# A change to a kernel

A Trainium2 kernel in Tile. Each change is traced through the code before it is run; then its result is given, and at the end why.

## The inputs

From the reference program:

~~~python
D_MODEL = 2048
BATCH = 1
SEQ = 256
DEPTH = 2
CHUNK = 64
HG_HEADS = 6
HG_DK = 128
HG_DV = 128
HG_W = HG_HEADS * HG_DV
S5_GROUP_CH = 16
S5_W = 512
S5_GROUPS = S5_W // S5_GROUP_CH
S5_STATE = 64
RET_HEADS = 6
RET_DK = 64
RET_DV = 128
RET_W = RET_HEADS * RET_DV
D_MIX = HG_W + S5_W + RET_W
IN_SIZES = (HG_W, HG_W, HG_W, HG_W,
            S5_W,
            RET_HEADS * RET_DK, RET_HEADS * RET_DK,
            RET_W, RET_W)
N_IN = sum(IN_SIZES)
D_FF = 5632
CONV_W = 3
NORM_EPS = 1e-6
ROPE_BASE = 10000.0
kernel_name = "hymba_style_hgrn2_s5_retention_convffn"
_drawn_inputs = setup_inputs
def setup_inputs(seed: int = 0) -> dict:
    key = jax.random.key(seed)
    ks = jax.random.split(key, 24)
    f32 = jnp.float32
    nrm = lambda k, s, sc: jax.random.normal(k, s, f32) * sc
    gain = lambda k, s: 1.0 + 0.02 * jax.random.normal(k, s, f32)
    n = jnp.arange(S5_STATE, dtype=f32)
    return {
        "x": jax.random.normal(ks[0], (BATCH, SEQ, D_MODEL), f32),
        "w_in": nrm(ks[1], (DEPTH, D_MODEL, N_IN), D_MODEL ** -0.5),
        "w_out": nrm(ks[2], (DEPTH, D_MIX, D_MODEL), D_MIX ** -0.5),
        "mix_beta": gain(ks[3], (DEPTH, D_MIX)),
        "hg_lb_logits": jax.random.normal(ks[4], (DEPTH, HG_HEADS * HG_DK), f32),
        "hg_onorm": gain(ks[5], (DEPTH, HG_DV)),
        "s5_lam_re": -0.5 + 0.01 * jax.random.normal(ks[6], (DEPTH, S5_GROUPS, S5_STATE), f32),
        "s5_lam_im": math.pi * n + 0.01 * jax.random.normal(ks[7], (DEPTH, S5_GROUPS, S5_STATE), f32),
        "s5_log_dt": jax.random.uniform(ks[8], (DEPTH, S5_GROUPS), f32, math.log(1e-3), math.log(1e-1)),
        "s5_b_re": nrm(ks[9], (DEPTH, S5_GROUPS, S5_STATE, S5_GROUP_CH), (2 * S5_GROUP_CH) ** -0.5),
        "s5_b_im": nrm(ks[10], (DEPTH, S5_GROUPS, S5_STATE, S5_GROUP_CH), (2 * S5_GROUP_CH) ** -0.5),
        "s5_c_re": nrm(ks[11], (DEPTH, S5_GROUPS, S5_GROUP_CH, S5_STATE), S5_STATE ** -0.5),
        "s5_c_im": nrm(ks[12], (DEPTH, S5_GROUPS, S5_GROUP_CH, S5_STATE), S5_STATE ** -0.5),
        "s5_d": jax.random.normal(ks[13], (DEPTH, S5_W), f32),
        "s5_w_glu": nrm(ks[14], (DEPTH, S5_W, S5_W), S5_W ** -0.5),
        "s5_b_glu": nrm(ks[15], (DEPTH, S5_W), 0.01),
        "ffn_w_up": nrm(ks[16], (DEPTH, D_MODEL, 2 * D_FF), D_MODEL ** -0.5),
        "ffn_conv_w": nrm(ks[17], (DEPTH, CONV_W, 2 * D_FF), CONV_W ** -0.5),
        "ffn_conv_b": nrm(ks[18], (DEPTH, 2 * D_FF), 0.01),
        "ffn_w_down": nrm(ks[19], (DEPTH, D_FF, D_MODEL), D_FF ** -0.5),
        "g_pre_mix": gain(ks[20], (DEPTH, D_MODEL)),
        "g_post_mix": gain(ks[21], (DEPTH, D_MODEL)),
        "g_pre_ffn": gain(ks[22], (DEPTH, D_MODEL)),
        "g_post_ffn": gain(ks[23], (DEPTH, D_MODEL)),
    }
def setup_inputs(seed=0):
    import zlib
    import numpy as np
    out = dict(_drawn_inputs(seed))
    spreads = {}
    factors = {'hg_onorm': 3.337,
     's5_lam_re': 200.0,
     's5_c_re': 120.44,
     's5_b_glu': 64.0,
     'ffn_conv_b': 4.397,
     'g_post_ffn': 3.132,
     's5_lam_im': 41.512,
     's5_log_dt': 42.768,
     's5_b_re': 57.544,
     's5_b_im': 59.712,
     's5_c_im': 64.0}
    for name, (base, spread) in spreads.items():
        noise = np.random.default_rng([zlib.crc32(name.encode()), seed]).standard_normal(out[name].shape)
        drawn = base * np.exp(spread * noise) if base else spread * noise
        out[name] = __import__('jax').numpy.asarray(drawn.astype(out[name].dtype))
    for name, factor in factors.items():
        out[name] = (out[name] * factor).astype(out[name].dtype)
    return out
~~~

## The kernel

This version passes the check below. Parts that the changes do not touch are left out, as marked.

~~~python
import math
from contextlib import ExitStack
import concourse.bass as bass
import concourse.tile as tile
from concourse import mybir
from concourse._compat import with_exitstack
F32 = mybir.dt.float32
F32R = mybir.dt.float32r
I32 = mybir.dt.int32
U8 = mybir.dt.uint8
AF = mybir.ActivationFunctionType
ALU = mybir.AluOpType
MULT, ADD, SUB = ALU.mult, ALU.add, ALU.subtract
P = 128
T = 256
D = 2048
KD = D // P
HEADS = 6
SW = 512
FF = 5632
KF = FF // P
EPS = 1e-6
DEBUG = False
LV = [1, 2, 4, 8, 16, 32, 64]
C_HQ, C_HF, C_HI, C_HG, C_SU, C_RQ, C_RK, C_RV, C_RG = 0, 768, 1536, 2304, 3072, 3584, 3968, 4352, 5120
PK = {}
_o = 0
for _n, _w in (
    ("gpre", 16), ("gpost", 16), ("fpre", 16), ("fpost", 16), ("beta", 16), ("onorm", 1), ("s5d", 4),
    ("bglu", 4), ("cw0", 88), ("cw1", 88), ("cw2", 88), ("cb", 88), ("lre", 16), ("lim", 16), ("ldt", 16), ("lb", 6),
):
    PK[_n] = (_o, _w)
    _o += _w
NPK = _o
CS = {}
_o = 0
for _n, _w in (("ident", 128), ("rot", 128), ("cos", 256), ("sin", 256), ("causal", 256), ("lmask", 448),
               ("gneg", 12), ("gpos", 12), ("gpos2", 12)):
    CS[_n] = (_o, _w)
    _o += _w
NCS = _o
class Group:
    def __init__(self, kind, w, runs, c0, width, xop, evac, pre=None, kouter=False):
        self.kind, self.w, self.c0, self.width, self.xop, self.evac = kind, w, c0, width, xop, evac
        self.pre = pre or {}
        self.nt = width // P if kind == "cm" else 2
        self.ps = None
        self.wide = False
        self.chunks = [Chunk(self, ks, i) for i, ks in enumerate(runs)]
        self.chunks[-1].last = True
class Chunk:
    def __init__(self, g, ks, i):
        self.g, self.ks, self.i, self.last = g, ks, i, False
        self.raw = None
        self.early = False
        self.parts = []
@with_exitstack
def trunk_kernel(ctx, tc, x, w_in, w_out, w_glu, w_up, w_down, pk, s5bc, cst, out, depth=2):
    nc = tc.nc
    V, S, PE, G = nc.vector, nc.scalar, nc.tensor, nc.gpsimd
    const = ctx.enter_context(tc.tile_pool(name="const", bufs=1))
    xp = ctx.enter_context(tc.tile_pool(name="xp", bufs=1))
    hp = ctx.enter_context(tc.tile_pool(name="hp", bufs=8))
    rawp = ctx.enter_context(tc.tile_pool(name="rawp", bufs=3))
    wp = ctx.enter_context(tc.tile_pool(name="wp", bufs=4))
    kp = ctx.enter_context(tc.tile_pool(name="kp", bufs=19))
    sm = ctx.enter_context(tc.tile_pool(name="sm", bufs=2))
    mp = ctx.enter_context(tc.tile_pool(name="mp", bufs=4, space=bass.MemoryType.PSUM))
    sp = ctx.enter_context(tc.tile_pool(name="sp", bufs=3, space=bass.MemoryType.PSUM))
    nb = ctx.enter_context(tc.tile_pool(name="nb", bufs=1, space=bass.MemoryType.PSUM))
    cnt = [0]
    def nm(s):
        cnt[0] += 1
        return f"{s}{cnt[0]}"
    def k4(dt=F32):
        return kp.tile([P, 1024], dt, tag="k", name=nm("k"))
    def spt():
        return sp.tile([P, 512], F32, tag="sp", name=nm("sp"))
    def h4(dt):
        return hp.tile([P, 4, T], dt, tag="h", name=nm("h"))
    def small(w, tag, bufs=2, dt=F32):
        return sm.tile([P, w], dt, tag=tag, name=nm(tag), bufs=bufs)
    cs = const.tile([P, NCS], F32, name="cs")
    pks = const.tile([P, depth * NPK], F32, name="pks")
    ones = const.tile([P, P], F32, name="ones")
    invd = const.tile([P, 1], F32, name="invd")
    lmask = const.tile([P, 448], U8, name="lmask")
    lbt = const.tile([P, 24], F32, name="lbt")
    xs = [xp.tile([P, 4, T], F32, name=f"x{g}") for g in range(4)]
    def C(n, a=0, b=None):
        o, w = CS[n]
        return cs[:, o + a:o + (w if b is None else b)]
    def PC(l, n, a=0, b=None):
        o, w = PK[n]
        o += l * NPK
        return pks[:, o + a:o + (w if b is None else b)]
    ident = C("ident")
    def ts(out, a, s1, s2, op0, op1=None):
        if op1 is None:
            V.tensor_scalar(out, a, s1, None, op0=op0)
        else:
            V.tensor_scalar(out, a, s1, s2, op0=op0, op1=op1)
    def tt(out, a, b, op):
        V.tensor_tensor(out, a, b, op=op)
    def stt(out, a, s, b, op0, op1):
        V.scalar_tensor_tensor(out, a, s, b, op0=op0, op1=op1)
    def rsqrt(o, v, n):
        a = small(n, f"rq{n}")
        ts(o.bitcast(I32), v.bitcast(I32), -0.5, float(0x5F3759DF), MULT, ADD)
        w = small(n, f"rw{n}")
        ts(w, v, -0.5, None, MULT)
        for _ in range(3):
            for c in range(n):
                j = slice(c, c + 1)
                stt(a[:, j], o[:, j], w[:, j], o[:, j], MULT, MULT)
            for c in range(n):
                j = slice(c, c + 1)
                stt(o[:, j], a[:, j], 1.5, o[:, j], ADD, MULT)
    def rsqrt_wide(o, v, n):
        a = small(n, f"rq{n}")
        ts(o.bitcast(I32), v.bitcast(I32), -0.5, float(0x5F3759DF), MULT, ADD)
        for _ in range(3):
            tt(a, o, o, MULT)
            stt(a, a, -0.5, v, MULT, MULT)
            stt(o, a, 1.5, o, ADD, MULT)
    MAGIC = 12582912.0
    def exp_acc(x, n, want_m1=False):
        t = small(8 * n, f"ex{n}", 1)
        q = [t[:, i * n:(i + 1) * n] for i in range(8)]
        xc, k, r, p, e, m1, msk, res = q
        ts(xc, x, -87.3, 88.0, ALU.max, ALU.min)
        ts(k, xc, 1.4426950408889634, MAGIC, MULT, ADD)
        ts(k, k, MAGIC, None, SUB)
        stt(r, k, -0.693359375, xc, MULT, ADD)
        stt(r, k, 2.12194440e-4, r, MULT, ADD)
        ts(p, r, 1.0 / 5040, 1.0 / 720, MULT, ADD)
        tt(p, p, r, MULT)
        for cc in (1.0 / 120, 1.0 / 24, 1.0 / 6, 0.5, 1.0):
            stt(p, p, cc, r, ADD, MULT)
        ts(e.bitcast(I32), k, 127.0, None, ADD)
        ts(e.bitcast(I32), e.bitcast(I32), 23, None, ALU.logical_shift_left)
        tt(m1, p, e, MULT)
        tt(res, m1, e, ADD)
        ts(msk, x, -87.3, None, ALU.is_ge)
        tt(res, res, msk, MULT)
        if want_m1:
            ts(e, e, -1.0, None, ADD)
            tt(m1, m1, e, ADD)
        return res, m1
    def stat_rs(acc, diag=True):
        ps = nb.tile([P, 512], F32, tag="nb", name=nm("nb"))
        for i in range(2):
            PE.matmul(ps[:, T + i:T + i + 1], lhsT=acc[:, i * P:(i + 1) * P], rhs=invd, start=True, stop=True)
        v = small(2, "rv")
        ts(v, ps[:, T:T + 2], EPS, None, ADD)
        rs = small(2, "rs", 4)
        rsqrt(rs, v, 2)
        if not diag:
            return rs, None
        d = small(T, "dg", 1)
        for i in range(2):
            ts(d[:, i * P:(i + 1) * P], ident, rs[:, i:i + 1], None, MULT)
        return rs, d
    def bcast(d):
        bc = nb.tile([P, 512], F32, tag="nb", name=nm("nb"))
        PE.matmul(bc[:, 0:T], lhsT=ones, rhs=d, start=True, stop=True)
        return bc[:, 0:T]
    def bcast_sb(d):
        bc = bcast(d)
        rsb = small(T, "rsb", 2)
        V.tensor_copy(rsb, bc)
        return rsb
    class Norm:
        def __init__(self, l, gname):
            self.l, self.gn = l, gname
            self.hi, self.lo = [None] * 4, [None] * 4
            self.acc = None
            self.rs = self.rsb = None
        def group(self, g):
            self.hi[g], self.lo[g] = h4(F32R), h4(F32R)
            for q in range(4):
                k = 4 * g + q
                gc = PC(self.l, self.gn, k, k + 1)
                S.activation(out=self.hi[g][:, q, :], in_=xs[g][:, q, :], func=AF.Identity, scale=gc)
                stt(self.lo[g][:, q, :], xs[g][:, q, :], gc, self.hi[g][:, q, :].bitcast(F32), MULT, SUB)
        def sq(self, g):
            if g == 0:
                self.acc = k4()
                S.activation(out=self.acc, in_=xs[g].rearrange("p a t -> p (a t)"), func=AF.Square)
            else:
                t = k4()
                S.activation(out=t, in_=xs[g].rearrange("p a t -> p (a t)"), func=AF.Square)
                tt(self.acc, self.acc, t, ADD)
        def finish(self):
            a = self.acc
            tt(a[:, 0:512], a[:, 0:512], a[:, 512:1024], ADD)
            tt(a[:, 0:256], a[:, 0:256], a[:, 256:512], ADD)
            self.rs, d = stat_rs(a[:, 0:256])
            self.rsb = bcast_sb(d)
        def op(self, k):
            return self.hi[k // 4][:, k % 4, :], self.lo[k // 4][:, k % 4, :]
    class Post:
        def __init__(self, l, gname, final=False):
            self.l, self.gn = l, gname
            self.final = final
            self.y = [None] * 4
            self.yps = [None] * 2
            self.acc = None
        def tile(self, k, src):
            first = self.acc is None
            if first:
                self.acc = small(T, "pacc", 1)
            t = self.acc if first else small(T, "psq", 2)
            S.activation(out=t, in_=src, func=AF.Square)
            gc = PC(self.l, self.gn, k, k + 1)
            if not self.final:
                if k % 4 == 0:
                    self.y[k // 4] = h4(F32)
                S.activation(out=self.y[k // 4][:, k % 4, :], in_=src, func=AF.Identity, scale=gc)
            else:
                y = src
                S.activation(out=y, in_=src, func=AF.Identity, scale=gc)
                if k % 4 == 0:
                    self.yps = [spt() for _ in range(2)]
                for i in range(2):
                    PE.transpose(self.yps[i][:, (k % 4) * P:(k % 4 + 1) * P], y[:, i * P:(i + 1) * P], ident)
            if not first:
                tt(self.acc, self.acc, t, ADD)
            if self.final and k % 4 == 3 and k < 12:
                self.y[k // 4] = h4(F32)
                yv = self.y[k // 4].rearrange("p a t -> p (a t)")
                for i in range(2):
                    S.copy(out=yv[:, i * 512:(i + 1) * 512], in_=self.yps[i])
        def stats(self):
            _, d = stat_rs(self.acc)
            self.bc = bcast(d)
        def add(self, g):
            y = self.y[g]
            if g == 0:
                for q in range(4):
                    tt(y[:, q, :], y[:, q, :], self.bc, MULT)
                    tt(xs[g][:, q, :], xs[g][:, q, :], y[:, q, :], ADD)
                    if q == 0:
                        self.rsb = small(T, "rsb", 2)
                        S.copy(out=self.rsb, in_=self.bc)
            else:
                tt(y, y, self.rsb.unsqueeze(1).to_broadcast([P, 4, T]), MULT)
                tt(xs[g], xs[g], y, ADD)
    def dma(ch):
        g = ch.g
        ch.raw = rawp.tile([P, 2048], F32, tag="raw", name=nm("raw"))
        n = 0
        ks = ch.ks
        while n < len(ks):
            m = n + 1
            while m < len(ks) and ks[m] == ks[m - 1] + 1:
                m += 1
            nc.sync.dma_start(
                out=ch.raw[:, n * g.width:m * g.width].rearrange("p (k f) -> p k f", f=g.width),
                in_=g.w[ks[n] * P:(ks[n] + m - n) * P, g.c0:g.c0 + g.width].rearrange("(k p) f -> p k f", p=P),
            )
            n = m
    def split(ch, part):
        g = ch.g
        nk = len(ch.ks)
        h = (nk + 1) // 2
        a, b = (0, h) if part == 0 else (h, nk)
        if a == b:
            return
        n = (b - a) * g.width
        if ch.early:
            hi, lo = k4(F32R), k4(F32R)
        else:
            hi = wp.tile([P, 1024], F32R, tag="hi", name=nm("whi"))
            lo = wp.tile([P, 1024], F32R, tag="lo", name=nm("wlo"))
        src = ch.raw[:, a * g.width:b * g.width]
        S.copy(out=hi[:, 0:n], in_=src)
        tt(lo[:, 0:n], src, hi[:, 0:n].bitcast(F32), SUB)
        for k in range(a, b):
            o = (k - a) * g.width
            ch.parts.append((hi[:, o:o + g.width], lo[:, o:o + g.width]))
    def mms(ch, kk, j):
        g = ch.g
        whi, wlo = ch.parts[kk]
        xhi, xlo = g.xop(ch.ks[kk])
        first = ch.i == 0 and kk == 0
        last = ch.last and kk == len(ch.ks) - 1
        if g.kind == "cm":
            o = g.ps[j][:, 0:T]
            a, b = whi[:, j * P:(j + 1) * P], wlo[:, j * P:(j + 1) * P]
            PE.matmul(o, lhsT=a, rhs=xhi, start=first, stop=False)
            PE.matmul(o, lhsT=a, rhs=xlo, start=False, stop=False)
            PE.matmul(o, lhsT=b, rhs=xhi, start=False, stop=last)
        else:
            o = g.ps[j][:, 0:g.width]
            a, b = xhi[:, j * P:(j + 1) * P], xlo[:, j * P:(j + 1) * P]
            PE.matmul(o, lhsT=a, rhs=whi, start=first, stop=False)
            PE.matmul(o, lhsT=a, rhs=wlo, start=False, stop=False)
            PE.matmul(o, lhsT=b, rhs=whi, start=False, stop=last)
    wide = [0]
    def matmul(ch):
        g = ch.g
        if ch.i == 0:
            g.ps = []
            for _ in range(g.nt):
                if g.wide:
                    use_sp = wide[0] % 7 >= 4
                    wide[0] += 1
                    g.ps.append(spt() if use_sp else mp.tile([P, 512], F32, tag="mp", name=nm("mp")))
                else:
                    g.ps.append(mp.tile([P, 512], F32, tag="mp", name=nm("mp")))
        nk = len(ch.ks)
        if ch.last:
            for j in range(g.nt):
                for kk in range(nk):
                    mms(ch, kk, j)
        else:
            for kk in range(nk):
                for j in range(g.nt):
                    mms(ch, kk, j)
    class Mix:
        def __init__(self, l):
            self.l = l
            self.hi, self.lo = [None] * 4, [None] * 4
            self.done = set()
        def slot(self, k):
            if self.hi[k // 4] is None:
                self.hi[k // 4], self.lo[k // 4] = k4(F32R), k4(F32R)
            o = (k % 4) * T
            return self.hi[k // 4][:, o:o + T], self.lo[k // 4][:, o:o + T]
        op = slot
    def scale_cols(l, nrm, j, ps, dst):
        tt(dst, ps[:, 0:T], nrm.rsb, MULT)
    def s5_gen(l, st):
        bc = k4()
        nc.sync.dma_start(out=bc, in_=s5bc[l])
        sp_ = sm.tile([P, 26 * 16], F32, tag="s5p", name=nm("s5p"), bufs=1)
# ... lines 338 to 342 left out
        V.tensor_copy(dt, e)
        ts(lr, PC(l, "lre"), -1e-4, None, ALU.min)
        tt(t1, lr, dt, MULT)
        yield 1500
        m, m1 = exp_acc(t1, 16, True)
        V.tensor_copy(mag, m)
        V.tensor_copy(em1, m1)
        tt(th, li, dt, MULT)
        ts(n_, th, 1.0 / (2 * math.pi), MAGIC, MULT, ADD)
        ts(n_, n_, MAGIC, None, SUB)
        c1 = 6.28125
        c2 = 0.0019350051879882812
        c3 = 2 * math.pi - c1 - c2
        stt(r_, n_, -c1, th, MULT, ADD)
        stt(r_, n_, -c2, r_, MULT, ADD)
        stt(r_, n_, -c3, r_, MULT, ADD)
        ts(hs, r_, 0.5, None, MULT)
        ts(hs, hs, 1.5707963, -1.5707963, ALU.min, ALU.max)
        ts(hc, hs, 1.5707963, None, ADD)
        S.activation(out=q[18], in_=hs, func=AF.Sin)
        S.activation(out=q[19], in_=hc, func=AF.Sin)
        yield 2500
        stt(sn, hs, 2.0, hc, MULT, MULT)
        stt(s2, hs, 2.0, hs, MULT, MULT)
        ts(cs_, s2, -1.0, 1.0, MULT, ADD)
        tt(ni, mag, sn, MULT)
        tt(nr, mag, s2, MULT)
        tt(nr, em1, nr, SUB)
        tt(den, lr, lr, MULT)
        tt(t1, li, li, MULT)
# ... lines 373 to 379 left out
        tt(t1, nr, li, MULT)
        tt(ci, ci, t1, SUB)
        tt(ci, ci, t2, MULT)
        yield 1500
        Z = k4()
# ... lines 385 to 395 left out
        for h in range(2):
            r = slice(h * 64, h * 64 + 64)
            c = slice(h * 16, h * 16 + 16)
            tt(Zv[r, 0, :, c], wv[r, 0], wv[r, 1], SUB)
            tt(Zv[r, 1, :, c], wv[r, 2], wv[r, 3], ADD)
        yield 3000
# ... lines 402 to 469 left out
            def bt(t):
                return t[:, i * T:(i + 1) * T].unsqueeze(1).to_broadcast([P, 4, T])
            def v4(t):
                return t.rearrange("p (c z) -> p c z", c=4)
# ... lines 474 to 529 left out
        S.copy(out=st.gh, in_=u)
# ... lines 531 to 533 left out
    def head_out(l, st, half, lhs, v, on, ret):
        pss = []
        for i in range(2):
            ps = spt()
            pss.append(ps)
            for h in range(3):
                H = 3 * half + h
# ... lines 541 to 556 left out
        rs = small(6, "hrs")
# ... lines 558 to 561 left out
        for i in range(2):
            for h in range(3):
                H = 3 * half + h
# ... lines 565 to 567 left out
    def gate_out(l, st, half, on, base, scol):
        for h in range(3):
            H = 3 * half + h
            ps = spt()
            for i in range(2):
                PE.transpose(ps[:, i * P:(i + 1) * P], on[i][:, H * P:(H + 1) * P], ident)
            hi, lo = st.mix.slot(base + H)
            S.activation(out=hi, in_=ps[:, 0:T], func=AF.Identity, scale=scol(H))
            stt(lo, ps[:, 0:T], scol(H), hi.bitcast(F32), MULT, SUB)
            st.mix.done.add(base + H)
            yield 400
    def hg_gen(l, st):
        A, A01 = [None, None], [None, None]
        for half in range(2):
# ... lines 582 to 584 left out
            KR = k4()
            S.activation(out=KR[:, 0:768], in_=f[:, 0:768], func=AF.Sigmoid, scale=-1.0)
            for h in range(3):
                H = 3 * half + h
# ... lines 589 to 593 left out
            Q = st.zq[half]
# ... lines 595 to 612 left out
            pt = sm.tile([P, 384], F32, tag="k15", name=nm("pt"), bufs=3)
            cur = f
            oth = pt
            for li, B in enumerate(LV):
# ... lines 617 to 627 left out
                N = 384 // B
# ... lines 629 to 638 left out
            for h in range(3):
                PE.matmul(ps[:, h * P:(h + 1) * P], lhsT=KR[:, h * T:h * T + P], rhs=Q[:, h * T + P:(h + 1) * T],
                          start=True, stop=True)
            yield 0
            A01[half] = sm.tile([P, 384], F32, tag="k15", name=nm("a01"), bufs=3)
            S.copy(out=A01[half], in_=ps[:, 0:384])
            st.zf[half] = st.zq[half] = None
        while not st.hv_ready:
            yield 0
        def lhs(H, i):
            hf, h = divmod(H, 3)
            a = A[hf]
            if i == 0:
                return [(a[:, (2 * h) * P:(2 * h + 1) * P], 0)]
            return [(A01[hf][:, h * P:(h + 1) * P], 0), (a[:, (2 * h + 1) * P:(2 * h + 2) * P], 1)]
        st.hon = [k4(), k4()]
        for half in range(2):
            yield from head_out(l, st, half, lhs, st.hv, st.hon, False)
        st.hv = None
        st.ho_ready = True
    def rt_gen(l, st):
        while not st.rk_ready:
            yield 0
        for z in (st.rq, st.rk):
            pa, pb = spt(), spt()
            for j in range(3):
                o = (pa, pb)[j // 2][:, (j % 2) * T:(j % 2 + 1) * T]
                PE.matmul(o, lhsT=C("rot"), rhs=z[:, j * T:(j + 1) * T], start=True, stop=True)
            yield 0
            t = k4()
# ... lines 669 to 676 left out
        A = []
        for H in range(6):
            j, r = H // 2, (H % 2) * 64
            ps = spt()
            PE.matmul(ps[:, 0:T], lhsT=k[r:r + 64, j * T:j * T + P], rhs=q[r:r + 64, j * T:(j + 1) * T],
                      start=True, stop=True, tile_position=(r, 0))
            PE.matmul(ps[:, T:T + P], lhsT=k[r:r + 64, j * T + P:(j + 1) * T], rhs=q[r:r + 64, j * T + P:(j + 1) * T],
                      start=True, stop=True, tile_position=(r, 0))
            yield 0
            if H % 2 == 0:
                A.append(k4())
            o = (H % 2) * 384
            tt(A[-1][:, o:o + T], ps[:, 0:T], C("causal"), MULT)
            tt(A[-1][:, o + T:o + 384], ps[:, T:T + P], C("causal", 0, P), MULT)
            yield 600
        st.rq = st.rk = None
        while not st.rv_ready:
            yield 0
        def lhs(H, i):
            a = A[H // 2][:, (H % 2) * 384:(H % 2) * 384 + 384]
            if i == 0:
                return [(a[:, 0:P], 0)]
            return [(a[:, P:T], 0), (a[:, T:384], 1)]
        st.ron = [k4(), k4()]
        for half in range(2):
            yield from head_out(l, st, half, lhs, st.rv, st.ron, True)
        st.rv = None
        st.ro_ready = True
    def gates_gen(l, st, half, which):
        on = st.hon if which == "h" else st.ron
        base = 0 if which == "h" else 10
        if which == "h":
            def scol(H):
                return st.hsc[:, H:H + 1]
        else:
            def scol(H):
                return PC(l, "beta", 10 + H, 11 + H)
        yield from gate_out(l, st, half, on, base, scol)
    class St:
        pass
    side = []
    chunks = []
    def runs(n, w, a=0):
        m = 2048 // w
        if w == 384:
            m = 4
        ks = list(range(a, a + n))
        return [ks[i:i + m] for i in range(0, n, m)]
    def drain(gens, n=10 ** 9):
        for gen in gens:
            for _ in range(n):
                try:
                    next(gen)
                except StopIteration:
                    break
    def drain_all():
        while side:
            for gen in list(side):
                try:
                    next(gen)
                except StopIteration:
                    side.remove(gen)
    def layer(l):
        st = St()
        st.mix = Mix(l)
        st.hf_ready, st.hq_ready = [False] * 2, [False] * 2
        st.zf, st.zq = [None] * 2, [None] * 2
        st.u_ready = st.s5_done = st.hv_ready = st.rk_ready = st.rv_ready = st.ho_ready = st.ro_ready = False
        n1 = Norm(l, "gpre")
        n2 = Norm(l, "fpre")
        p1 = Post(l, "gpost")
        p2 = Post(l, "fpost", l == depth - 1)
        groups = []
        def cm(c0, width, evac, **kw):
            groups.append(Group("cm", w_in[l], runs(KD, width), c0, width, n1.op, evac, **kw))
        def tm(c0, width, evac, **kw):
            groups.append(Group("tm", w_in[l], runs(KD, width), c0, width, n1.op, evac, **kw))
        def ev_u(j, ps):
            if j == 0:
                st.u = k4()
            tt(st.u[:, j * T:(j + 1) * T], ps[:, 0:T], n1.rsb, MULT)
            if j == 3:
                st.u_ready = True
        def ev_z(lst, rdy, half):
            def f(j, ps):
                if j == 0:
                    lst[half] = k4()
                tt(lst[half][:, j * T:(j + 1) * T], ps[:, 0:T], n1.rsb, MULT)
                if j == 2:
                    rdy[half] = True
            return f
        def ev_r(name):
            def f(j, ps):
                if j == 0:
                    setattr(st, name, k4())
                tt(getattr(st, name)[:, j * T:(j + 1) * T], ps[:, 0:T], n1.rsb, MULT)
                if j == 2 and name == "rk":
                    st.rk_ready = True
            return f
        def ev_hv(half):
            def f(i, ps):
                if half == 0 and i == 0:
                    st.hv = [k4(), k4()]
                S.activation(out=st.hv[i][:, half * 384:(half + 1) * 384], in_=ps[:, 0:384], func=AF.Identity,
                             scale=n1.rs[:, i:i + 1])
                if half == 1 and i == 1:
                    st.hv_ready = True
            return f
        def ev_rv(half):
            def f(i, ps):
                if half == 0 and i == 0:
                    st.rv = [k4(), k4()]
                    st.vsc = small(12, "vsc")
                    for t in range(2):
                        for hh in range(2):
                            o = hh * 6 + t * 3
                            ts(st.vsc[:, o:o + 3], C("gneg", o, o + 3), n1.rs[:, t:t + 1], None, MULT)
                for h in range(3):
                    H = 3 * half + h
                    o = half * 6 + i * 3 + h
                    S.activation(out=st.rv[i][:, H * P:(H + 1) * P], in_=ps[:, h * P:(h + 1) * P], func=AF.Identity,
                                 scale=st.vsc[:, o:o + 1])
                if half == 1 and i == 1:
                    st.rv_ready = True
            return f
        def ev_gate(which, half):
            def f(i, ps):
                rdy = "ho_ready" if which == "h" else "ro_ready"
                push(lambda: getattr(st, rdy))
                on = st.hon if which == "h" else st.ron
                g = sm.tile([P, 384], F32, tag="gt", name=nm("gt"), bufs=2)
                S.activation(out=g, in_=ps[:, 0:384], func=AF.Silu, scale=n1.rs[:, i:i + 1])
                o = on[i][:, half * 384:(half + 1) * 384]
                tt(o, o, g, MULT)
                if i == 1:
                    side.append(gates_gen(l, st, half, which))
            return f
        def ev_glu(j, ps):
            sg = small(T, "psq", 2)
            S.activation(out=sg, in_=ps[:, 0:T], func=AF.Sigmoid, bias=PC(l, "bglu", j, j + 1))
            yj = st.y[:, j * T:(j + 1) * T]
            stt(yj, yj, PC(l, "beta", 6 + j, 7 + j), sg, MULT, MULT)
            hi, lo = st.mix.slot(6 + j)
            S.copy(out=hi, in_=yj)
            tt(lo, yj, hi.bitcast(F32), SUB)
            st.mix.done.add(6 + j)
            if j == 3:
                st.y = st.gh = st.gl = None
        def start_mix():
            side.append(s5_gen(l, st))
            side.append(hg_gen(l, st))
            side.append(rt_gen(l, st))
            st.hsc = small(6, "hsc")
            ts(st.hsc, PC(l, "beta", 0, 6), PC(l, "onorm"), None, MULT)
        def push(cond):
            n = 0
            while not cond():
                for gen in list(side):
                    try:
                        next(gen)
                    except StopIteration:
                        side.remove(gen)
                n += 1
                assert n < 5000
        def need_s5():
            push(lambda: st.s5_done)
        def need_mix(ks):
            return lambda: push(lambda: all(k in st.mix.done for k in ks))
        if l == 0:
            b0 = first_pre(n1, start_mix)
        else:
            b0 = bound_pre(prev[0], n1, start_mix)
        cm(C_SU, 512, ev_u, pre=b0)
        if l > 0:
            for ch in groups[0].chunks[1:3]:
                ch.early = True
        cm(C_HF, 384, ev_z(st.zf, st.hf_ready, 0))
        cm(C_HQ, 384, ev_z(st.zq, st.hq_ready, 0))
        cm(C_HF + 384, 384, ev_z(st.zf, st.hf_ready, 1))
        cm(C_HQ + 384, 384, ev_z(st.zq, st.hq_ready, 1))
        cm(C_RQ, 384, ev_r("rq"))
        cm(C_RK, 384, ev_r("rk"))
        tm(C_HI, 384, ev_hv(0))
        tm(C_HI + 384, 384, ev_hv(1))
        tm(C_RV, 384, ev_rv(0))
        tm(C_RV + 384, 384, ev_rv(1))
        tm(C_HG, 384, ev_gate("h", 0))
        tm(C_HG + 384, 384, ev_gate("h", 1))
        tm(C_RG, 384, ev_gate("r", 0))
        tm(C_RG + 384, 384, ev_gate("r", 1))
        op = [None] * 4
        for part, order in ((0, [[0, 1, 2, 3], [4, 5, 10, 11]]), (1, [[12, 13, 14, 15], [6, 7, 8, 9]])):
            if part == 1:
                groups.append(Group("cm", w_glu[l], [[0, 1, 2, 3]], 0, 512,
                                    lambda k: (st.gh[:, k * T:(k + 1) * T], st.gl[:, k * T:(k + 1) * T]), ev_glu,
                                    pre={0: [need_s5]}))
            for c in range(4):
                if part == 0:
                    def ev(j, ps, c=c):
                        if j == 0:
                            op[c] = k4()
                        S.copy(out=op[c][:, j * T:(j + 1) * T], in_=ps[:, 0:T])
                else:
                    def ev(j, ps, c=c):
                        t = op[c][:, j * T:(j + 1) * T]
                        tt(t, ps[:, 0:T], t, ADD)
                        p1.tile(4 * c + j, t)
                gr = Group("cm", w_out[l], order, c * 512, 512, st.mix.op, ev)
                if c == 0:
                    gr.pre = {n: [need_mix(ks)] for n, ks in enumerate(order)}
                groups.append(gr)
        gsets = [(0, 6), (6, 11)]
        bf = bound_pre(p1, n2, None)
        first_up = True
        for a, b in gsets:
            gt_hi, gt_lo = {}, {}
            def ev_up(q, is_val, box, gt_hi=gt_hi, gt_lo=gt_lo):
                def f(j, ps):
                    if j == 0:
                        box["u", is_val] = k4()
                        box["c", is_val] = k4()
                    u = box["u", is_val][:, j * T:(j + 1) * T]
                    c = box["c", is_val][:, j * T:(j + 1) * T]
                    col = (44 if is_val else 0) + 4 * q + j
                    tt(u, ps[:, 0:T], n2.rsb, MULT)
                    S.activation(out=c, in_=u, func=AF.Identity, scale=PC(l, "cw2", col, col + 1),
                                 bias=PC(l, "cb", col, col + 1))
                    stt(c[:, 1:T], u[:, 0:T - 1], PC(l, "cw1", col, col + 1), c[:, 1:T], MULT, ADD)
                    stt(c[:, 2:T], u[:, 0:T - 2], PC(l, "cw0", col, col + 1), c[:, 2:T], MULT, ADD)
                    if j == 3:
                        c4 = box["c", is_val]
                        if not is_val:
                            S.activation(out=c4, in_=c4, func=AF.Silu)
                        else:
                            tt(c4, c4, box["c", 0], MULT)
                            gt_hi[q], gt_lo[q] = k4(F32R), k4(F32R)
                            S.copy(out=gt_hi[q], in_=c4)
                            tt(gt_lo[q], c4, gt_hi[q].bitcast(F32), SUB)
                return f
            for q in range(a, b):
                box = {}
                for v in (0, 1):
                    gr = Group("cm", w_up[l], runs(KD, 512), v * FF + q * 512, 512, n2.op,
                               ev_up(q, v, box), pre=bf if first_up else None)
                    gr.wide = True
                    if first_up:
                        for ch in gr.chunks[1:3]:
                            ch.early = True
                    groups.append(gr)
                    first_up = False
            def gop(k, gt_hi=gt_hi, gt_lo=gt_lo):
                o = (k % 4) * T
                return gt_hi[k // 4][:, o:o + T], gt_lo[k // 4][:, o:o + T]
            for c in range(4):
                if a == 0:
                    def ev(j, ps, c=c):
                        if j == 0:
                            yp[c] = k4()
                        S.copy(out=yp[c][:, j * T:(j + 1) * T], in_=ps[:, 0:T])
                else:
                    def ev(j, ps, c=c):
                        t = yp[c][:, j * T:(j + 1) * T]
                        tt(t, ps[:, 0:T], t, ADD)
                        p2.tile(4 * c + j, t)
                        if j == 3:
                            yp[c] = None
                gr = Group("cm", w_down[l], runs(4 * (b - a), 512, 4 * a), c * 512, 512, gop, ev)
                if l == depth - 1 and a > 0 and c == 0:
                    gr.pre = {0: [lambda: side.append(xtok_gen())]}
                groups.append(gr)
        prev[0] = p2
        return groups
    yp = [None] * 4
    xtok = []
    def xtok_gen():
        for g in range(4):
            xt_ = h4(F32).rearrange("p a t -> p (a t)")
            xtok.append(xt_)
            for i in range(2):
                ps = spt()
                for q in range(4):
                    PE.transpose(ps[:, q * P:(q + 1) * P], xs[g][:, q, i * P:(i + 1) * P], ident)
                S.copy(out=xt_[:, i * 512:(i + 1) * 512], in_=ps)
                yield 1000
    prev = [None]
    def bound_pre(post, nrm, extra):
        def f0():
            post.stats()
            post.add(0)
            nrm.group(0)
            if extra:
                extra()
        def fg(g):
            def f():
                post.add(g)
                nrm.group(g)
                nrm.sq(g - 1)
                if g == 3:
                    nrm.sq(3)
                    nrm.finish()
            return f
        return {0: [f0], 1: [fg(1)], 2: [fg(2)], 3: [fg(3)]}
    xt = []
    def first_pre(n1, extra):
        def fg(g):
            def f():
                for q in range(4):
                    ps = spt()
                    for i in range(2):
                        o = ((4 * g + q) % 8) * P
                        PE.transpose(ps[:, i * P:(i + 1) * P], xt[g // 2][i][:, o:o + P], ident)
                    S.copy(out=xs[g][:, q, :], in_=ps[:, 0:T])
                n1.group(g)
                if g:
                    n1.sq(g - 1)
                if g == 0:
                    extra()
                if g == 3:
                    n1.sq(3)
                    n1.finish()
            return f
        return {g: [fg(g)] for g in range(4)}
    def lower_bounds():
        lg = [PC(l, "lb") for l in range(2)] if depth == 2 else [PC(0, "lb")]
        t = small(6 * 8, "lbw", 1)
        q = [t[:, 6 * i:6 * i + 6] for i in range(8)]
        if depth == 1:
            V.memset(lbt[:, 0:6], 0.0)
        else:
            mx, d0, e0, e1, s_, c1 = q[:6]
            dd = small(12, "lbd", 1)
            tt(mx, lg[0], lg[1], ALU.max)
            tt(dd[:, 0:6], lg[0], mx, SUB)
            tt(dd[:, 6:12], lg[1], mx, SUB)
            e, _ = exp_acc(dd, 12)
            tt(s_, e[:, 0:6], e[:, 6:12], ADD)
            V.reciprocal(s_, s_)
            tt(e0, e[:, 0:6], s_, MULT)
            tt(e1, e[:, 6:12], s_, MULT)
            tt(c1, e0, e1, ADD)
            tt(lbt[:, 0:6], e0, e0, SUB)
            tt(lbt[:, 12:18], c1, e0, SUB)
        for l in range(depth):
            ts(lbt[:, 12 * l + 6:12 * l + 12], lbt[:, 12 * l:12 * l + 6], -1.0, 1.0, MULT, ADD)
    allg = []
    for l in range(depth):
        allg += layer(l)
    for g in allg:
        chunks += g.chunks
    xf = x.rearrange("b t d -> (b t) d")
    nc.sync.dma_start(out=cs[:, 0:P], in_=cst[:, 0:P])
    for c in range(2):
        pair = []
        for i in range(2):
            a = k4()
            nc.sync.dma_start(out=a, in_=xf[i * P:(i + 1) * P, c * 1024:(c + 1) * 1024])
            pair.append(a)
        xt.append(pair)
        if c == 0:
            nc.sync.dma_start(out=pks, in_=pk)
            dma(chunks[0])
    nc.sync.dma_start(out=cs[:, P:NCS], in_=cst[:, P:NCS])
    G.memset(ones, 1.0)
    G.memset(invd, 1.0 / D)
    V.tensor_copy(lmask, C("lmask"))
    lower_bounds()
    n = len(chunks)
    nd = [1, 0]
    def feed(i):
        while nd[1] < n and (nd[1] <= i + 1 or (nd[1] <= i + 4 and all(c.early for c in chunks[i + 2:nd[1] + 1]))):
            while nd[0] < min(n, nd[1] + 3):
                dma(chunks[nd[0]])
                nd[0] += 1
            c = chunks[nd[1]]
            split(c, 0)
            split(c, 1)
            c.raw = None
            nd[1] += 1
    feed(-1)
    for i, ch in enumerate(chunks):
        for f in ch.g.pre.get(ch.i, []):
            f()
        matmul(ch)
        if ch.last:
            for j in range(ch.g.nt):
                ch.g.evac(j, ch.g.ps[j])
            ch.g.ps = None
        ch.parts = []
        feed(i)
        budget = 3300 if not ch.last else 1800
        progress = True
        while budget > 0 and side and progress:
            progress = False
            for gen in list(side):
                if budget <= 0:
                    break
                try:
                    c = next(gen)
                    progress = progress or c > 0
                    budget -= c
                except StopIteration:
                    side.remove(gen)
                    progress = True
    drain_all()
    p2 = prev[0]
    rs, _ = stat_rs(p2.acc, diag=False)
    of = out.rearrange("b t d -> (b t) d")
    for g in range(4):
        for i in range(2):
            y = p2.yps[i] if g == 3 else p2.y[g].rearrange("p a t -> p (a t)")[:, i * 512:(i + 1) * 512]
            xt_ = xtok[g][:, i * 512:(i + 1) * 512]
            stt(xt_, y, rs[:, i:i + 1], xt_, MULT, ADD)
            nc.sync.dma_start(out=of[i * P:(i + 1) * P, g * 512:(g + 1) * 512], in_=xt_)
def _pack(inputs, np):
    def g(n):
        return np.asarray(inputs[n])
    L = g("x").shape[0] and g("w_in").shape[0]
    def cols(a):
        return np.ascontiguousarray(a.reshape(-1, 128).T)
    pk = []
    for l in range(L):
# ... lines 1098 to 1107 left out
        }
        pk.append(np.concatenate([parts[n] for n in PK], axis=1))
    pk = np.ascontiguousarray(np.concatenate(pk, axis=1))
    bs = [g("s5_b_re"), g("s5_b_im"), g("s5_c_re").transpose(0, 1, 3, 2), g("s5_c_im").transpose(0, 1, 3, 2)]
# ... lines 1112 to 1114 left out
def _consts(np):
    f = np.float32
    c = np.zeros((128, NCS), f)
    def put(n, a):
        o, w = CS[n]
        c[:, o:o + w] = a
    p = np.arange(128)
    put("ident", np.eye(128))
    rot = np.zeros((128, 128))
    for m in range(128):
        b, r = divmod(m, 64)
        if r < 32:
            rot[b * 64 + r + 32, m] = -1.0
        else:
            rot[b * 64 + r - 32, m] = 1.0
    put("rot", rot)
# ... lines 1131 to 1152 left out
def kernel(**inputs):
# ... lines 1154 to 1159 left out
    arrs = [("x", inputs["x"]), ("w_in", inputs["w_in"]), ("w_out", inputs["w_out"]), ("w_glu", inputs["s5_w_glu"]),
            ("w_up", inputs["ffn_w_up"]), ("w_down", inputs["ffn_w_down"]), ("pk", pk), ("s5bc", s5bc),
            ("cst", _consts(_np))]
    nc = _bacc.Bacc("TRN2", target_bir_lowering=False, num_devices=1)
    arrays, args = {}, []
    for name, a in arrs:
        a = _np.ascontiguousarray(a)
        arrays[f"in_{name}_dram"] = a
        args.append(nc.dram_tensor(f"in_{name}_dram", a.shape, _mybir.dt.from_np(a.dtype), kind="ExternalInput").ap())
    args.append(nc.dram_tensor("out_0_dram", (1, 256, 2048), _mybir.dt.float32, kind="ExternalOutput").ap())
# ... lines 1170 to 1174 left out
~~~

## The check

Each version is built for the chip and then run in the instruction-level simulator with its race detector on. The run must end, and the outputs must be finite and agree with the reference within bounds. A version can fail by a data race, a semaphore race, a deadlock, NaN or inf, wrong values, a read of memory that it has not written, or a refusal by the build. The simulator fills memory that was never written with NaN and refuses most reads of bytes that still belong to an earlier tile. Tile gives a tile its slot at its first write; tiles of one tag take their slots in the order in which the code first writes them, while other ready work may be reordered; a deadlock over slots is found when the kernel is built.

## Change 1, to the kernel above

~~~diff
--- before.py
+++ after.py
@@ -53,6 +53,7 @@
         self.g, self.ks, self.i, self.last = g, ks, i, False
         self.raw = None
         self.early = False
+        self.hold = False
         self.parts = []
 @with_exitstack
 def trunk_kernel(ctx, tc, x, w_in, w_out, w_glu, w_up, w_down, pk, s5bc, cst, out, depth=2):
@@ -69,6 +70,7 @@
     sp = ctx.enter_context(tc.tile_pool(name="sp", bufs=3, space=bass.MemoryType.PSUM))
     nb = ctx.enter_context(tc.tile_pool(name="nb", bufs=1, space=bass.MemoryType.PSUM))
     cnt = [0]
+    after = []
     def nm(s):
         cnt[0] += 1
         return f"{s}{cnt[0]}"
@@ -158,8 +160,8 @@
         if not diag:
             return rs, None
         d = small(T, "dg", 1)
-        for i in range(2):
-            ts(d[:, i * P:(i + 1) * P], ident, rs[:, i:i + 1], None, MULT)
+        ts(d[:, 0:P], ident, rs[:, 0:1], None, MULT)
+        S.activation(out=d[:, P:T], in_=ident, func=AF.Identity, scale=rs[:, 1:2])
         return rs, d
     def bcast(d):
         bc = nb.tile([P, 512], F32, tag="nb", name=nm("nb"))
@@ -181,8 +183,11 @@
             for q in range(4):
                 k = 4 * g + q
                 gc = PC(self.l, self.gn, k, k + 1)
-                S.activation(out=self.hi[g][:, q, :], in_=xs[g][:, q, :], func=AF.Identity, scale=gc)
-                stt(self.lo[g][:, q, :], xs[g][:, q, :], gc, self.hi[g][:, q, :].bitcast(F32), MULT, SUB)
+                a = S.activation(out=self.hi[g][:, q, :], in_=xs[g][:, q, :], func=AF.Identity, scale=gc)
+                b = V.scalar_tensor_tensor(self.lo[g][:, q, :], xs[g][:, q, :], gc, self.hi[g][:, q, :].bitcast(F32),
+                                           op0=MULT, op1=SUB)
+                if g == 0 and q == 0:
+                    after.append((a, b))
         def sq(self, g):
             if g == 0:
                 self.acc = k4()
@@ -850,7 +855,9 @@
         if l > 0:
             for ch in groups[0].chunks[1:3]:
                 ch.early = True
+            groups[0].chunks[3].hold = True
         cm(C_HF, 384, ev_z(st.zf, st.hf_ready, 0))
+        pass
         cm(C_HQ, 384, ev_z(st.zq, st.hq_ready, 0))
         cm(C_HF + 384, 384, ev_z(st.zf, st.hf_ready, 1))
         cm(C_HQ + 384, 384, ev_z(st.zq, st.hq_ready, 1))
@@ -922,6 +929,7 @@
                     if first_up:
                         for ch in gr.chunks[1:3]:
                             ch.early = True
+                        gr.chunks[3].hold = True
                     groups.append(gr)
                     first_up = False
             def gop(k, gt_hi=gt_hi, gt_lo=gt_lo):
@@ -963,6 +971,7 @@
         def f0():
             post.stats()
             post.add(0)
+            after.clear()
             nrm.group(0)
             if extra:
                 extra()
@@ -1042,14 +1051,20 @@
     lower_bounds()
     n = len(chunks)
     nd = [1, 0]
+    LOOK = 5
     def feed(i):
-        while nd[1] < n and (nd[1] <= i + 1 or (nd[1] <= i + 4 and all(c.early for c in chunks[i + 2:nd[1] + 1]))):
+        while nd[1] < n and (nd[1] <= i + 1 or (nd[1] <= i + LOOK and all(c.early for c in chunks[i + 2:nd[1] + 1]))):
             while nd[0] < min(n, nd[1] + 3):
                 dma(chunks[nd[0]])
                 nd[0] += 1
             c = chunks[nd[1]]
-            split(c, 0)
-            split(c, 1)
+            if after and c.hold:
+                with tc.issue_after(after[0][0].ins), tc.issue_after(after[0][1].ins):
+                    split(c, 0)
+                    split(c, 1)
+            else:
+                split(c, 0)
+                split(c, 1)
             c.raw = None
             nd[1] += 1
     feed(-1)
~~~

### Trace

1. The diff, in order.
- `Chunk` gains the flag `hold = False`.
- A Python list `after = []` is made in the kernel body.
- `stat_rs`: the second half of the `dg` tile, `d[:, P:T]`, is written by ScalarE from `ident` and `rs[:, 1:2]`. VectorE keeps `d[:, 0:P]`.
- `Norm.group`: the same two instructions per q, with their return values kept. At g == 0 and q == 0 the pair goes into `after`.
- `layer`: `groups[0].chunks[3].hold = True` for l > 0, and a bare `pass`.
- FFN: `gr.chunks[3].hold = True` on the first up group.
- `bound_pre.f0`: `after.clear()` before `nrm.group(0)`.
- `feed`: the window constant goes from 4 to `LOOK = 5`. A held chunk's two splits are traced inside two `tc.issue_after` blocks.
No pool, tag, depth or shape changes.

2. Who writes `d`, and who reads it? `d = small(T, "dg", 1)` is [128, 256] fp32 with one slot. VectorE fills columns 0 to 127 and ScalarE 128 to 255. `bcast` reads all 256 in `PE.matmul(bc[:, 0:T], lhsT=ones, rhs=d, ...)`. The two writes are disjoint and together cover everything the matmul reads, so no NaN column is left. Both are ordinary tile accesses, so Tile orders the matmul after both engines, and orders a later `dg` write after that matmul.

3. Is the ScalarE form legal, and equal in value? It computes `func(scale * in + bias)`; the Trainium skill allows scale as a [128,1] per-partition pointer and gives fp32 internal compute. Input `ident` is SBUF [128, 128] and output SBUF [128, 128] fp32. Off the diagonal the product is 0, on it `rs`, and Identity has a 1-ulp budget. The matmul by `ones` then yields `rs` per token as before, to rounding. This op touches no PSUM.

4. Could the ScalarE read of `rs` meet a recycled buffer? `rs` has tag "rs" with 4 slots. `rsqrt` on VectorE finishes it before either diagonal is written, and the ScalarE read is a tracked cross-engine dependency. The number of `rs` allocations is unchanged, so the long-lived `n1.rs` keeps its slot as it did.

5. Does the one-slot "nb" chain acquire a cycle? `stat_rs` takes nb for the statistics, and `ts(v, ps[:, T:T + 2], ...)` is its last read. `bcast` takes nb again once that read is done. The ScalarE diagonal reads only `rs` and `ident`, and nothing before it needs `bc`. Every arrow runs from earlier to later program text, so this closes.

6. `Norm.group` for g = 0, q = 0: `a` writes `hi[0][:, 0, :]`, and `b` reads it and writes `lo[0][:, 0, :]`. The direct call `V.scalar_tensor_tensor(out, a, s, b, op0=, op1=)` matches the body of `stt`: operands and operators keep their places (MULT, then SUB). Values are unchanged. `.ins` is taken from the returned object; the printed code shows no other use of that attribute, so its existence rests on the builder's instruction wrapper.

7. Which pair is in `after` when a held chunk is split? `runs(16, 512)` has m = 4, so the groups concerned have chunks 0 to 3 and index 3 exists. Let the group's first chunk be number s.
- Before `matmul(s)`, pre 0 runs `f0`: clear, then `nrm.group(0)` appends the new pair. `after[0]` is this boundary's pair.
- Layer 0's `first_pre` appends one pair without clearing. No chunk of its group is held, and the FFN boundary clears that pair before its own held chunk.
- At `feed(-1)` the list is empty, but chunk 0 has `hold` False.

8. When is s+3 split, and does LOOK move that? The loop condition needs `nd[1] <= i + 1`, or all of `chunks[i + 2:nd[1] + 1]` early.
- At i = s−1: s passes by the first clause. s+1 checks [s+1] and s+2 checks [s+1, s+2], both early. s+3 includes itself, which is not early, so the loop stops.
- At i = s: s+3 checks [s+2, s+3] and fails.
- At i = s+1: s+3 checks [s+3] and fails.
- At i = s+2: `nd[1] = s+3 <= s+3` passes.
- At i = s−2: s+1 checks [s, s+1], and s is not early.
An early run is two chunks long, so the greatest reach is i + 3. Neither 4 nor 5 binds, so the `kp` tiles taken for early splits are the same in number and order.

9. Does the edge point backwards? The split of s+3 is traced at `feed(s+2)`, after f0 of chunk s. `a` and `b` are therefore earlier instructions, and the outer test `if after and c.hold` finds them. The ScalarE copies get an edge to `a`, and the VectorE subtractions one to `b`. The nested blocks concern different engines. The edges are NoSync between instructions of one engine, so they add no semaphore wait and take none away; data dependencies stay tracked.

10. Could holding those splits deadlock a slot ring?
- Raw: `rawp` has 3 slots. `feed` issues DMAs to nd+2 outside the block. Holding s+3 delays later loads.
- wp: each of "hi" and "lo" has 4 slots and a non-early chunk uses 2 of each. Chunk s+3 takes the slots after chunk s, since s+1 and s+2 live in `kp`. Those slots wait for matmuls of chunks before s.
- What do `a` and `b` need? `post.stats`, `post.add(0)`, two "h" slots and `xs[0]`. Those come from chunks before s and earlier norm tiles, not from chunk s+3 or a later raw buffer.
No path leads from `a` or `b` back to the held split, so the cycle question closes.

11. Would s's own matmuls need s+3? Its chain is s, s+1, s+2, s+3 in one PSUM accumulation. Chunk s needs `n.hi[0]` and its own parts, and `matmul(s+3)` comes last anyway. Accumulation flags are untouched.

12. Omitted regions include parts of `head_out`, `hg_gen` and `rt_gen`; none carries a changed line.

13. Weighing: no fault was found. The riskiest new access is ScalarE's write of `d[:, P:T]` beside VectorE's half; it closes because the matmul `rhs=d` depends on both tracked writes. The riskiest scheduling change is the held split, which closes by f0 preceding `feed(s+2)`. What remains is the builder's handling of `.ins` and nested `issue_after`. The forecast is a pass.

Verdict before the run: it passes the check (chance of passing: 92 in 100).

### Result

The version passed the check.

## Why change 1 passed

A near version deadlocked:

~~~text
DeadlockException: Deadlock detected!
Tile s5p1630_13564 (needed by I-13585, InstTensorScalarPtr from kernel.py::102) is waiting for a slot of tag 's5p' of pool 'sm' (bufs=1); all of that tag's slots are held by s5p32_248.
Tile sp106_815 (needed by I-816, InstMatmult from kernel.py::467) is waiting for a slot of tag 'sp' of pool 'sp' (bufs=3); all of that tag's slots are held by sp91_700, sp92_701, sp93_702.
Tile mp158_1217 (needed by I-1222, InstMatmult from kernel.py::296) is waiting for a slot of tag 'mp' of pool 'mp' (bufs=4); all of that tag's slots are held by mp123_939, mp124_940, mp125_941, mp157_1216.
[cut]
~~~

From that version to this one:

~~~diff
--- before.py
+++ after.py
@@ -858,5 +858,5 @@
             groups[0].chunks[3].hold = True
         cm(C_HF, 384, ev_z(st.zf, st.hf_ready, 0))
-        groups[0].wide = groups[1].wide = (l == 0)
+        pass
         cm(C_HQ, 384, ev_z(st.zq, st.hq_ready, 0))
         cm(C_HF + 384, 384, ev_z(st.zf, st.hf_ready, 1))
@@ -1052,5 +1052,5 @@
     n = len(chunks)
     nd = [1, 0]
-    LOOK = 4
+    LOOK = 5
     def feed(i):
         while nd[1] < n and (nd[1] <= i + 1 or (nd[1] <= i + LOOK and all(c.early for c in chunks[i + 2:nd[1] + 1]))):
~~~

The riskiest place is the PSUM ring of tag "sp", with 3 slots, which main groups and side generators can share. Here `pass` leaves both first groups of layer 0 non-wide, so `matmul` gives them "mp" tiles.

In the near version, `groups[0].wide = groups[1].wide = (l == 0)` sends them through `use_sp = wide[0] % 7 >= 4`. Group 0 counts 0 to 3 and takes four "mp" tiles. Group 1, with nt = 3, counts 4 to 6 and takes all three "sp" slots until `ev_z` reads them. That fits the message: sp91, sp92 and sp93 hold every slot, while sp106, needed by a matmul likely in `s5_gen`, waits for one. The return edge is likely the code-order "k" ring, where `ev_z` calls `k4()` after side work. s5p32 is still held, so layer 0's S5 work never ended.

The up groups are also wide, but `need_mix` has already run the mixer's generators, and `xtok_gen` starts only at the last layer's second set of down groups.

`LOOK` does not bind: two early chunks let a split reach at most i + 3. The `issue_after` edges also hold, since `f0` records its pair before the held split is traced.

The deciding rule is the slot rule given in the check, applied to the code; the message confirms the full ring.

On a chip. No chip run of this version is shown, and a pass in the simulator leaves that open.

The trace in hindsight. Steps 8 to 10 clear the scheduling edits and step 2 the split diagonal, but the near version carries the same edits, apart from the value of `LOOK`, which does not bind, and deadlocked, so they do not decide between the two. Step 1 lists the bare `pass`, but no step examines the shared "sp" ring that the near version's line filled.

Step 8 is false in one reading: "At i = s−2: s+1 checks [s, s+1], and s is not early." There `nd[1]` is s, so the list is [s] and the loop stops before s+1 is considered. Its limit of i + 3 still holds.

Step 6 rested partly on a guess about `.ins`, and step 13 kept nested `issue_after` open; the result settles that both build. The run also settles the deadlock doubt of step 10 for this build.

To carry over. When main groups may borrow PSUM slots from a tag that interleaved generators also use, count whether one group can take the whole ring before its evacuation, and check which generators are still live then.
